# A change to a kernel

A Trainium2 kernel in Tile. Each change is traced through the code before it is run; then its result is given, and at the end why.

## The inputs

From the reference program:

~~~python
D_MODEL = 2048
BATCH = 1
SEQ = 256
DEPTH = 1
GRID_W = 64
CTX_LEN = 256
NORM_EPS = 1e-6
RW_HEADS = 16
RW_HEAD_DIM = 64
RW_WIDTH = RW_HEADS * RW_HEAD_DIM
RW_DECAY_RANK = 96
RW_ICLR_RANK = 96
RW_GATE_RANK = 64
RW_GN_EPS = 64e-5
RW_COLS = 3 * RW_WIDTH + 2 * RW_DECAY_RANK + 2 * RW_ICLR_RANK + RW_GATE_RANK
RW_SPLITS = (RW_WIDTH, 2 * RW_WIDTH, 3 * RW_WIDTH, 3 * RW_WIDTH + 2 * RW_DECAY_RANK,
             3 * RW_WIDTH + 2 * RW_DECAY_RANK + 2 * RW_ICLR_RANK)
GDN_HEADS = 8
GDN_HEAD_DIM = 128
GDN_WIDTH = GDN_HEADS * GDN_HEAD_DIM
GDN_CONV = 5
GDN_CHUNK = 64
GDN_CONV_COLS = 3 * GDN_WIDTH
GDN_AB_COLS = 4 * GDN_HEADS
GATE_COLS = 2 * D_MODEL
IN_SPLITS = (RW_COLS, RW_COLS + GDN_CONV_COLS, RW_COLS + GDN_CONV_COLS + GDN_WIDTH,
             RW_COLS + GDN_CONV_COLS + GDN_WIDTH + GDN_AB_COLS)
N_IN = IN_SPLITS[-1] + GATE_COLS
FFN_HIDDEN = -(-8 * D_MODEL // (3 * 256)) * 256
kernel_name = 'hybrid_rwkv7_gdn_dit_block'
~~~

The reference program's inputs, by name, type and shape:

~~~text
x: float32 [1, 256, 2048]
c: float32 [1, 2048]
ctx: float32 [1, 256, 2048]
c_ctx: float32 [2048]
w_ada: float32 [1, 2048, 12288]
b_ada: float32 [1, 12288]
norm1_w: float32 [1, 2048]
w_in: float32 [1, 2048, 11744]
rw_mu: float32 [1, 3520]
rw_w0: float32 [1, 2, 1024]
rw_w2: float32 [1, 2, 96, 1024]
rw_a0: float32 [1, 2, 1024]
rw_a2: float32 [1, 2, 96, 1024]
rw_g2: float32 [1, 64, 1024]
rw_k_k: float32 [1, 1024]
rw_k_a: float32 [1, 1024]
rw_r_k: float32 [1, 16, 64]
rw_ln_w: float32 [1, 1024]
rw_ln_b: float32 [1, 1024]
gdn_conv_w: float32 [1, 5, 3072]
gdn_a_log: float32 [1, 2, 8]
gdn_dt_bias: float32 [1, 2, 8]
gdn_norm_w: float32 [1, 128]
merge_p_a: float32 [1, 1024, 2048]
merge_p_b: float32 [1, 1024, 2048]
w_out: float32 [1, 2048, 2048]
norm2_w: float32 [1, 2048]
ffn_w_gate_up: float32 [1, 2048, 11264]
ffn_w_down: float32 [1, 5632, 2048]
final_norm_w: float32 [2048]
~~~

## The kernel

This version passes the check below. Parts that the changes do not touch are left out, as marked.

~~~python
import itertools
from contextlib import ExitStack
import numpy as np
import concourse.bacc as bacc
import concourse.bass as bass
import concourse.tile as tile
from concourse import mybir
from concourse.bass_utils import run_bass_kernel_spmd
F32 = mybir.dt.float32
F32R = mybir.dt.float32r
AF = mybir.ActivationFunctionType
ALU = mybir.AluOpType
PSUM = bass.MemoryType.PSUM
DRAM = bass.MemoryType.DRAM
P = 128
D = 2048
KT = D // P
T = 256
HID = 5632
NH = HID // P
NPAIR = 8
NGH = 8
DECAY = 0.6065306597126334
GATES_A, GATES_B = (6, 2, 3, 3, 0, 1, 4, 3), (2, 2, 0, 1, 0, 2, 10, 1)
RANK = dict(cast=-94, lowrank=-64, prepare=59, grams=34, inverse=-56, values=6, scan=-39, begin=196, head_scan=145, head_inverse=100, head_grams=123, decays=137, tokens=77, features=120, gate_out=137, lowrank_out=105, row_tile=486)
LAT = dict(dma=2.04, hop=0.255, own=0.092, grp=32, cg=4, turn=0.17)
LNEXP = "natural_log_exp_and_others"
SIGM = "sigmoid_and_others"
UNIT = 64 * 64 + 64
_C = {}
_n = 0
for _name, _w in (("ident", 128), ("ones", 128), ("bd64", 128), ("rmask", 256),
                  ("low16", 2), ("eye16", 32), ("tri", 256), ("aft", 256), ("past", 256), ("q4", 4), ("q2", 2),
                  ("eps", 1), ("gneps", 1)):
    _C[_name] = (_n, _n + _w)
    _n += _w
NC_COLS = _n
_P = {}
_n = 0
for _name, _w in (("n1", 16), ("n2", 16), ("nf", 16), ("bada", 96), ("mu", 24), ("mu_wa", 4),
                  ("mu_g", 1), ("w0", 16), ("a0", 16), ("kk", 8), ("ka", 8), ("rk", 8),
                  ("lnw", 8), ("lnb", 8), ("conv", 120), ("gnw", 1), ("alog", 1), ("dtb", 1)):
    _P[_name] = (_n, _n + _w)
    _n += _w
NP_COLS = _n
def const_array():
    c = np.zeros((P, NC_COLS), np.float32)
    def put(name, a):
        lo, hi = _C[name]
        c[:, lo:hi] = np.asarray(a, np.float32).reshape(P, hi - lo)
    i = np.arange(P)
    put("ident", np.eye(P))
    put("ones", np.ones((P, P)))
    put("bd64", (i[:, None] // 64) == (i[None] // 64))
    s, t = (i % 64)[:, None], np.arange(64)[None]
# ... lines 56 to 58 left out
    same = (i % 16)[:, None] == np.arange(16)[None]
# ... lines 60 to 70 left out
class Places:
    def __init__(self, pool, arena, *tags):
        self.pool, self.slots, at = pool, {}, 0
        for tag, n, bufs in tags:
            self.slots[tag] = itertools.cycle([arena[:, at + n * i:at + n * i + n] for i in range(bufs)])
            at += n * bufs
    def tile(self, shape, dtype, tag=None, name=None, bufs=1):
        tag = tag or name
        if tag not in self.slots:
            return self.pool.tile(shape, dtype, tag=tag, name=name, bufs=bufs)
        t = next(self.slots[tag])[:, :int(np.prod(shape[1:]))]
        ax = "abcd"[:len(shape) - 1]
        return t.rearrange(f"p ({' '.join(ax)}) -> p {' '.join(ax)}", **dict(zip(ax, shape[1:])))
HOP = LAT['hop']
class Op:
    def __init__(self, lane, cost, call, kind=None):
        self.lane, self.cost, self.call, self.kind = lane, cost, call, kind
class Lane:
    def __init__(self, engine, fixed, each, own, psum=0.0):
        self.engine, self.fixed, self.each, self.own, self.psum = engine, fixed, each, own, psum
# ... lines 91 to 119 left out
def slow(op):
    op.cost += 1.3
    return op
def quad(ops):
    for o in ops:
        o.cost *= 0.5
    return ops
class Loads:
    def __init__(self, queue):
        self.queue, self.free = queue, 0.0
    def __call__(self, out, src, slow=1.0):
        self.queue.dma_start(out, src)
        cost = int(np.prod(out.shape)) * 4 / 360e3 * slow
        self.free = max(self.free, weave.now) + cost
        return self.free + LAT["dma"] - weave.now
class Banks:
    def __init__(self, pool, tag, n):
        self.pool, self.tag, self.free = pool, tag, [0.0] * n
    def tile(self):
        return self.pool.tile([P, 512], F32, tag=self.tag, name=self.tag)
class Weave:
    def __init__(self):
        self.work, self.free, self.done, self.now, self.kind = [], {}, {}, 0.0, "split"
    def add(self, rank, gen, at=None):
        now = self.now
        w = [rank, gen, None, now if at is None else at, None, None]
        self.work.append(w)
        self.step(w, None)
        self.now = now
# ... lines 149 to 163 left out
    def there(self, w):
        x = w[5]
        if isinstance(x, tuple) and isinstance(x[0], Banks):
            return len(x[0].free) >= len(x)
        return bool(x.free) if isinstance(x, Banks) else x in self.done
    def take(self, w):
        x = w[5]
        w[5] = None
        if isinstance(x, tuple) and isinstance(x[0], Banks):
            w[3] = max([w[3]] + [b.free.pop(0) for b in x])
            return [b.tile() for b in x]
        if isinstance(x, Banks):
            w[3] = max(w[3], x.free.pop(0))
            return x.tile()
        w[3] = max(w[3], self.done[x] + HOP)
    def ready(self, *name):
        self.done[name] = self.now
    def release(self, banks):
        banks.free.append(self.now)
# ... lines 183 to 223 left out
def emit(ctx: ExitStack, tc, A, out, dbg=None):
    nc = tc.nc
    V, S, G, Q = nc.vector, nc.scalar, nc.gpsimd, nc.sync
    E = nc.tensor
    global weave
    weave = Weave()
# ... lines 230 to 233 left out
    cst = ent(tc.tile_pool(name="cst", bufs=1))
    wp = ent(tc.tile_pool(name="wp", bufs=2))
    pmm = ent(tc.tile_pool(name="pmm", bufs=3, space=PSUM))
    pa = ent(tc.tile_pool(name="pa", bufs=2, space=PSUM))
    pi = ent(tc.tile_pool(name="pi", bufs=1, space=PSUM))
    psq = ent(tc.tile_pool(name="psq", bufs=2, space=PSUM))
    dpool = ent(tc.tile_pool(name="dpool", bufs=1, space=DRAM))
    C = cst.tile([P, NC_COLS], F32, name="C")
    Q.dma_start(C, A["consts"])
    PR = cst.tile([P, NP_COLS], F32, name="PR")
    Q.dma_start(PR, A["prm"])
    def c_(name):
        return C[:, _C[name][0]:_C[name][1]]
    def p_(name, i=None, rows=P):
        lo, hi = _P[name]
        if i is None:
            return PR[:rows, lo:hi]
        return PR[:rows, lo + i:lo + i + 1]
    ident, ones, bd64 = c_("ident"), c_("ones"), c_("bd64")
# ... lines 253 to 259 left out
    mmb, pab, pib, psb = Banks(pmm, "mm", 3), Banks(pa, "pa", 2), Banks(pi, "pi", 1), Banks(psq, "s", 2)
    def pst(pool, tag, shape=None):
        return pool.tile([P, 512], F32, tag=tag, name=tag)
    mod = cst.tile([P, 96], F32, name="mod")
    NMU = 29
    om = cst.tile([P, NMU], F32, name="om")
    mq = cst.tile([P, NMU, 4], F32, name="mq")
    mc = cst.tile([P, NMU, 2], F32, name="mc")
# ... lines 268 to 273 left out
    omka = cst.tile([P, 8], F32, name="omka")
    V.tensor_scalar(omka, p_("ka"), -1.0, 1.0, ALU.mult, ALU.add)
    scanm = cst.tile([P, 512], mybir.dt.bfloat16, name="scanm")
    V.memset(scanm, 1.0)
    zero = cst.tile([P, 130], F32, name="zero")
# ... lines 279 to 282 left out
    def load_w(src, M, nk, kchunk=8, ks=0):
# ... lines 284 to 286 left out
        for k0, k1 in zip([ks] + ends, ends):
# ... lines 288 to 290 left out
            raw = wpool[-1].tile([P, 8, P], F32, tag="wraw", name="wraw", bufs=1) if len(wpool) > 1 and piece % 4 == 3 else \
                wp.tile([P, 8, P], F32, tag="wraw", name="wraw", bufs=3)
            hi, lo = (pool.tile([P, 8, P], F32R, tag=t, name=t, bufs=2) for t in ("whi", "wlo"))
# ... lines 294 to 301 left out
    def gemm(ps, wt, X, n, first=True, last=True):
        Xh, Xl = X
        for i, (k, hi, lo) in enumerate(wt):
            E.matmul(ps, hi, Xh[:, k, :n], start=first and i == 0, stop=False)
            E.matmul(ps, hi, Xl[:, k, :n], start=False, stop=False)
            E.matmul(ps, lo, Xh[:, k, :n], start=False, stop=last and i == len(wt) - 1)
    def split(hi, lo, src):
        S.copy(hi, src)
        V.tensor_sub(lo, src, hi.bitcast(F32))
    hx_ctx = ExitStack()
    hx = hx_ctx.enter_context(tc.tile_pool(name="hx", bufs=1, side="right"))
    H2 = (hx.tile([P, KT, 2, T], F32R, name="hxh"), hx.tile([P, KT, 2, T], F32R, name="hxl"))
    HX = tuple(t.rearrange("p k a t -> p k (a t)") for t in H2)
    def rms_scale(pool, parts, n, name, keep=False):
        ps = pst(pa, "pa")
        for i, sq in enumerate(parts):
            E.matmul(ps[:, :n], ones, sq, start=i == 0, stop=i == len(parts) - 1)
        r = pool.tile([P, n], F32, tag=name, name=name)
        S.activation(r, ps[:, :n], AF.Ln, bias=eps, scale=1.0 / D)
        if keep:
            two = pst(psq, "s")
            S.activation(two[:, :n], r, AF.Exp, scale=-0.5)
        S.activation(r, r, AF.Exp, scale=-0.5)
        return (two[:, :n], r) if keep else r
    def square_sum(pool, src, acc, first):
        sq = pool.tile([P, T], F32, tag="sq", name="sq", bufs=3)
        S.activation(acc if first else sq, src, AF.Square)
        return sq
    ck = cst.tile([P, KT, 2], F32, name="ck")
    Q.dma_start(ck, A["ck"])
    S.activation(ck, ck, AF.Silu)
    scr = [dpool.tile([2 * 8 * 2 * UNIT], F32, name=f"scr{i}") for i in range(2)]
    tscr = [dpool.tile([2 * 8 * 2 * UNIT], F32, name=f"tscr{i}") for i in range(2)]
    NE = 8
    with tc.tile_pool(name="p0", bufs=1) as p0, \
            tc.manual_schedule(engines={mybir.EngineType.PE, mybir.EngineType.DVE, mybir.EngineType.Activation,
                                        mybir.EngineType.SP}):
        modc = p0.tile([P, 32], F32, name="modc")
        xt = p0.tile([P, KT, T], F32, name="xt")
        ct = p0.tile([P, KT, T], F32, name="ct")
        ckr = p0.tile([P, KT, 2, 16], F32, name="ckr")
        low = [pst(pi, "pi"), pst(pmm, "mm"), pst(psq, "s"), pst(psq, "s"), pst(pmm, "mm"), pst(pa, "pa")]
        LOWS = ((0, P, 512), (P, P, 512), (2 * P, P, 512), (3 * P, 96, 512), (480, P, 512), (608, P, T))
        NL = 736
        aws, lws = {}, {}
        def load_ada(e, c):
            w = aws[e, c] = p0.tile([P, 4, 4, P], F32, tag="aw", name="aw", bufs=6)
            Q.dma_start(w, A["ada_first"][e, :, 4 * c:4 * c + 4])
        def load_low(e):
            lws[e] = [wp.tile([P, 8, P], F32, tag="wraw", name="wraw", bufs=3).rearrange("p k m -> p (k m)")[:, :NL]
                      for _ in range(2)]
            for k in range(2):
                Q.dma_start(lws[e][k], A["w_low"][e, :, k])
# ... lines 355 to 361 left out
        ps = pst(pa, "pa")
        for k in range(KT):
            sq = p0.tile([P, 2, T], F32, tag="sq", name="sq", bufs=4)
# ... lines 365 to 368 left out
        rs = p0.tile([P, 2, T], F32, name="rs")
        S.preload_act_table_set(LNEXP)
        V.tensor_copy(rs.rearrange("p a t -> p (a t)"), ps)
        ps = pst(pa, "pa")
        E.matmul(ps, ones, rs.rearrange("p a t -> p (a t)"), start=True, stop=True)
        S.activation(rs.rearrange("p a t -> p (a t)"), ps, AF.Ln, bias=eps, scale=1.0 / (32 * D))
        S.activation(rs, rs, AF.Exp, scale=-0.5)
        s1 = p0.tile([P, 2, 16], F32, name="s1")
        def ada_part(ps, e, c):
            for i in range(4):
                k = 4 * c + i
                for g in range(4):
                    E.matmul(ps[32 * g:32 * g + 32, 0:P], ckr[:, k].rearrange("p a b -> p (a b)"), aws[e, c][:, i, g],
                             start=k == 0, stop=k == KT - 1)
        def rows_of(e, ps, between):
            rows = p0.tile([P, 2, T], F32, tag="sq", name="rows", bufs=4)[:, 0, 0:P]
# ... lines 385 to 390 left out
            g = slice(2 * e, 2 * e + 2)
            for i, m in enumerate((mod, modc)):
                V.tensor_add(m[:, 0:32].rearrange("p (a k) -> p a k", a=2)[:, :, g], pv[:, :, :, 16 * i],
                             p_("bada")[:, 0:32].rearrange("p (a k) -> p a k", a=2)[:, :, g])
                V.scalar_tensor_tensor(s1[:, i, g], m[:, 16 + 2 * e:18 + 2 * e], 1.0, p_("n1")[:, g], ALU.add, ALU.mult)
            todo = [(src, i, k, m) for k in range(2 * e, 2 * e + 2) for i, (src, m) in enumerate(((xt, mod), (ct, modc)))]
            for src, i, k, m in todo:
                V.scalar_tensor_tensor(src[:, k, :], src[:, k, :], s1[:, i, k:k + 1], rs[:, i], ALU.mult, ALU.mult)
                S.activation(H2[0][:, k, i, :], src[:, k, :], AF.Identity, bias=m[:, k:k + 1])
            for src, i, k, m in todo:
                V.scalar_tensor_tensor(H2[1][:, k, i, :], src[:, k, :], m[:, k:k + 1], H2[0][:, k, i, :].bitcast(F32),
                                       ALU.add, ALU.subtract)
        def low_split(e):
            res = []
            for k in range(2):
                pool = p0 if e % 2 else wp
                hi, lo = (pool.tile([P, 8, P] if pool is wp else [P, NL], F32R, tag=f"{t}{k}" if pool is p0 else t, name=t,
                                    bufs=1 if pool is p0 else 2) for t in ("whi", "wlo"))
                if pool is wp:
                    hi, lo = (t.rearrange("p k m -> p (k m)")[:, :NL] for t in (hi, lo))
                S.copy(hi, lws[e][k])
                V.tensor_sub(lo, lws[e][k], hi.bitcast(F32))
                res.append((hi, lo))
            return res
        def low_products(e, w):
            for ps, (o, m, n) in zip(low, LOWS):
                for k in range(2):
                    gemm(ps[:m, :n], [(2 * e + k, w[k][0][:, o:o + m], w[k][1][:, o:o + m])], HX, n,
                         e == 0 and k == 0, e == NE - 1 and k == 1)
                yield
        TILES = ((0, 0), (2, 2), (2, 2), (2, 2), (1, 3), (2, 2), (1, 3), (1, 2), (2, 2))
        before = None
        for part in range(NE + 1):
            if part < NE:
                ps = pst(pmm, "mm")
            for c in range(2):
                if part + 1 < NE:
                    for i in (2 * c, 2 * c + 1):
                        load_ada(part + 1, i)
                if part < NE:
                    for i in (2 * c, 2 * c + 1):
                        ada_part(ps, part, i)
                if c == 0 and part < NE:
                    w = low_split(part)
                    if part + 1 < NE:
                        load_low(part + 1)
                for _ in itertools.islice(before or (), TILES[part][c]):
                    pass
            if part < NE:
                rows_of(part, ps, before or ())
                before = low_products(part, w)
            else:
                for _ in before:
                    pass
        for t in tscr:
            Q.dma_start(t.rearrange("(p a n) -> p a n", p=P, a=8), zero.unsqueeze(1).to_broadcast([P, 8, 130]))
    def shift(ps, M, j, dst, ctx_part=True):
        n = 512 if ctx_part else T
        yield s.activation(dst[:M, :n], ps[:M, :n], AF.Identity, scale=om[:M, j:j + 1])
        pg = ps[:M, 0:T].rearrange("p (r w) -> p r w", w=64)
        dg = dst[:M, 0:T].rearrange("p (r w) -> p r w", w=64)
        def add(o, i, sc):
            return v.scalar_tensor_tensor(o, i, sc, o, ALU.mult, ALU.add)
        yield add(dg[:, :, 1:64], pg[:, :, 0:63], mq[:M, j, 0:1])
        yield add(dg[:, :, 0:63], pg[:, :, 1:64], mq[:M, j, 1:2])
        yield add(dst[:M, 64:T], ps[:M, 0:T - 64], mq[:M, j, 2:3])
        yield add(dst[:M, 0:T - 64], ps[:M, 64:T], mq[:M, j, 3:4])
        if ctx_part:
            yield add(dst[:M, T + 1:512], ps[:M, T:511], mc[:M, j, 0:1])
            yield add(dst[:M, T:511], ps[:M, T + 1:512], mc[:M, j, 1:2])
    def blocks(t, n):
        a = t[0:16]
        return bass.AP(a.tensor, a.offset, [[1040, n], [64, 16], [1, 16]])
    def unit_rows(t, h, u0, nu):
        a = t[0:16]
        return bass.AP(a.tensor, a.offset + (2 * u0 + h) * UNIT, [[64, 64], [2 * UNIT, nu], [1, 64]])
    def invert(pool, Lt, parts, nu, which, full, fill):
# ... lines 468 to 470 left out
        T0 = pool.tile([P, nu, 64], F32, tag="iv0", name="T0")
        Tx = pool.tile([P, nu, 64], F32, tag="ivx", name="Tx", bufs=2)
# ... lines 473 to 483 left out
        xt = pool.tile([P, 512], F32, tag="XT", name="XT")
        X, TT = (xt[:, i:i + 256].rearrange("p (a b) -> p a b", a=16) for i in (0, 256))
# ... lines 486 to 489 left out
        prod = pool.tile([P, 64], F32, tag="prod", name="prod")
# ... lines 491 to 504 left out
        def N_(h, u):
            return T0[64 * h:64 * h + 64, u, :]
        def Nt_(h, u):
            return Tx[64 * h:64 * h + 64, u, :]
        fours = [(h, u, 32 * b, slice(64 * h + 32 * b, 64 * h + 32 * b + 32)) for u in range(nu) for h in range(2) for b in range(2)]
        Qm = xt[:, :16 * nu].rearrange("p (u c) -> p u c", c=16)
        ps = yield pib
# ... lines 512 to 534 left out
        def out(t, d, h, ps, low):
            rows = slice(64 * h + 32 * d, 64 * h + 32 * d + 32) if low else slice(64 * h + 32 - 32 * d, 64 * h + 64 - 32 * d)
            cols = slice(32 - 32 * d, 64 - 32 * d) if low else slice(32 * d, 32 * d + 32)
            return (s.copy if h else v.tensor_copy)(t[rows, us[d], cols],
                                                    ps[rows, 0:32 * h2].rearrange("p (i c) -> p i c", c=32))
        ps = yield pib
        yield [e.matmul(ps[dst, 32 * i:32 * i + 32], Lt(h, u)[cs, cd], T0[src, u, cs], start=True, stop=True)
               for i, h, u, src, dst, cs, cd in quads]
        qo = pool.tile([P, h2, 32], F32, tag="ivo", name="qo")
# ... lines 544 to 557 left out
    oad = dpool.tile([8, P, T], F32, name="oad")
    abd = dpool.tile([4, 32, P], F32, name="abd")
    gtok = cst.tile([P, 4, 16], F32, name="gtok")
    btok = cst.tile([P, 4, 16], F32, name="btok")
    gct = cst.tile([P, 4, 16], F32, name="gct")
    grow = dpool.tile([2, 16, 512], F32, name="grow")
    egc = cst.tile([P, 4, 16], F32, name="egc")
    eta = cst.tile([P, 4, 16], F32, name="eta")
    egl = cst.tile([P, 4, 16], F32, name="egl")
    sgd_ = dpool.tile([8, P, 4, 512], F32, name="sgd_")
    arp = ent(tc.tile_pool(name="arp", bufs=1))
    arena = arp.tile([P, 9544], F32, name="arena")
    rplaces = (("k", 512, 1), ("r", T, 1), ("t1", 512, 1), ("kd0", 512, 1), ("kd1", 512, 1), ("kkn", 512, 1), ("sg", 512, 1),
               ("ic", 512, 2), ("ei", 520, 1), ("LT", 1024, 2), ("XT", 512, 1), ("prod", 64, 1),
               ("ivo", 256, 1), ("iv0", 1024, 1), ("v", 512, 1), ("gt", T, 1))
    rk_ctx = ExitStack()
    rs = rk_ctx.enter_context(tc.tile_pool(name="rs", bufs=1, reuse_waits="tile"))
    def c3(t):
        return t.rearrange("p (c t) -> p c t", t=64)
    rpool = rs
    rs = Places(rs, arena, *rplaces)
    half = (slice(0, 64), slice(64, 128))
    pr = [{} for _ in range(NPAIR)]
    def turn(src, g0, ng, put):
        ps = yield pab
        yield [e.transpose(ps[:, P * g:P * g + P], src[:, P * (g0 + g):P * (g0 + g) + P], ident) for g in range(ng)]
        for j in range(2):
            yield [put(j, i, ps[half[i], 0:P * ng].rearrange("p (g k) -> p g k", k=P)[:, :, 64 * j:64 * j + 64])
                   for i in range(2)]
        weave.release(pab)
    for b in (pib, mmb, psb, psb, mmb, pab):
        b.free.pop()
    pr[0]["kps"], pr[0]["rps"] = low[4], low[5]
    sgd = rs.tile([64, T], F32, tag="sgd", name="sgd")
    def lowrank_out(p, j, ps, so):
        yield s.activation(so, ps, AF.Sigmoid, bias=p_("w0" if j < 2 else "a0", 8 * (j % 2) + p))
        weave.release(psb)
        yield s.dma_start(sgd_[p, :, j], so)
        yield 2.5
        if j == 3:
            weave.ready("lowrank", p)
    def lowrank():
        yield s.preload_act_table_set(SIGM)
        lin = rs.tile([P, 2, 8, 2, 64], F32, tag="KB", name="lin", bufs=2).rearrange("p a b c d -> p (a b c d)")[:96].rearrange("p (j t) -> p j t", j=4)
        raw = rs.tile([P, 4, 64], F32, tag="Y", name="raw").rearrange("p a b -> p (a b)")[:64]
        ab = rs.tile([P, 512], F32, tag="XT", name="ab")[:32]
        for j, b in ((0, pib), (2, psb), (1, mmb), (3, psb)):
            ps = low[j]
            yield from shift(ps, 96, 24 + j, lin[:, j])
            if j < 2:
                yield s.activation(lin[:, j], lin[:, j], AF.Tanh)
                yield s.copy(raw[32 * j:32 * j + 32], ps[96:P, 0:T])
            if j == 2:
                yield s.copy(ab, ps[96:P])
                Q.dma_start(abd.rearrange("b r t -> r b t"), ab.rearrange("r (b t) -> r b t", b=4))
            weave.release(b)
        out = [rs.tile([P, 8, 2, 64], F32, tag=f"VX{i}", name="lo").rearrange("p a b c -> p (a b c)") for i in range(2)]
        out = [t[:, n:n + 512] for t in out for n in (0, 512)]
        for p in range(NPAIR):
            if p == 2:
                yield from shift(raw, 64, 28, sgd, ctx_part=False)
                yield s.activation(sgd, sgd, AF.Sigmoid)
                yield "prepared", 0, 1
                yield s.preload_act_table_set(SIGM)
            if p % 2 == 0:
                w = wp.tile([P, 8, P], F32, tag="wraw", name="wraw", bufs=3)
                yield dq(w[:96], A["lora"][p // 2])
            for j in (0, 2, 1, 3):
                ps = yield psb
                yield e.matmul(ps, w[:96, 4 * (p % 2) + j], lin[:, j], start=True, stop=True)
                weave.add(RANK['lowrank_out'], lowrank_out(p, j, ps, out[j]))
    def prepare(p):
        o = pr[p]
        if p:
            yield "kgemm", p
        k = rs.tile([P, 512], F32, tag="k", name="k")
        yield from shift(o["kps"], P, 8 + p, k)
        weave.release(mmb)
        if p:
            yield "rgemm", p
        r = rs.tile([P, T], F32, tag="r", name="r")
        yield from shift(o["rps"], P, p, r, ctx_part=False)
        weave.release(mmb if p else pab)
        weave.ready("rdone", p)
        yield "lowrank", NPAIR - 1 if p else 0
        if p < 2:
            yield s.preload_act_table_set(LNEXP)
        kk = rs.tile([P, 512], F32, tag="kkn", name="kkn")
        yield s.activation(kk, k, AF.Square, scale=p_("kk", p))
        ps = yield pab
        yield e.matmul(ps, bd64, kk, start=True, stop=True)
        inv = rs.tile([P, 512], F32, tag="t1", name="inv")
        yield s.activation(inv, ps, AF.Ln, bias=eps)
        weave.release(pab)
        yield s.activation(inv, inv, AF.Exp, scale=-0.5)
        yield v.scalar_tensor_tensor(kk, k, p_("kk", p), inv, ALU.mult, ALU.mult)
        for d in range(2):
            if p:
                yield "grams", p - 1, d
            sg = rs.tile([P, 512], F32, tag="sg", name="sg")
            dq(sg, sgd_[p, :, d, :])
            ic = rs.tile([P, 512], F32, tag="ic", name="ic", bufs=2)
            yield dq(ic, sgd_[p, :, 2 + d, :])
            cs = sg
            ei = rs.tile([P, 8, 65], F32, tag="ei", name="ei")
# ... lines 663 to 666 left out
            else:
                G.memset(ei[:, :, 64:65], 1.0)
                inc, exc, end = ei[:, :, 0:64], ei[:, :, 1:65], ei[:, :, 0:1]
                yield v.tensor_tensor_scan(cs[:, ::-1], scanm, sg[:, ::-1], 0.0, ALU.mult, ALU.add)
            yield s.activation(inc, c3(cs), AF.Exp, scale=-DECAY)
            en = rs.tile([P, 512], F32, tag="t1", name="en")
            yield s.activation(en, cs, AF.Exp, scale=DECAY)
            if not d:
                if p > 1:
                    yield "inverse", p - 2
                if p > 2:
                    yield "scan", p - 3
                o["et"] = et = rs.tile([P, 16], F32, tag="et", name="et", bufs=3)
                o["LT"] = rs.tile([P, 2, 8, 64], F32, tag="LT", name="LT", bufs=2)
            yield v.tensor_copy(et[:, 8 * d:8 * d + 8].unsqueeze(2), end)
            la = o["la", d] = rs.tile([P, 4, 2, P], F32, tag=f"LAl{d}", name="LAl", bufs=3)
            lc = o["lc", d] = rs.tile([P, 4, 2, 64], F32, tag=f"LAc{d}", name="LAc", bufs=3)
            for j, h in enumerate(half):
                yield v.tensor_mul(la[h, :, j, 0:64], c3(kk)[h, 0:4, :], exc[h, 0:4, :])
                yield v.tensor_mul(la[h, :, j, 64:P], c3(r)[h], inc[h, 0:4, :])
                yield v.tensor_mul(lc[h, :, j, :], c3(kk)[h, 4:8, :], exc[h, 4:8, :])
            kd = rs.tile([P, 512], F32, tag=f"kd{d}", name="kd")
            yield v.tensor_scalar(kd, ic, p_("ka", p), omka[:, p:p + 1], ALU.mult, ALU.add)
            yield v.tensor_mul(kd, kd, k)
            if d == 0:
                if p > 2:
                    yield "out", p - 3
                o["kb"] = kb = rs.tile([P, T], F32, tag="bon", name="bon", bufs=3)
# ... lines 695 to 700 left out
            o["ic", d], o["kt", d] = ic, kd
            weave.ready("prepared", p, d)
        yield v.scalar_tensor_tensor(kb, kb, p_("rk", p), r, ALU.mult, ALU.mult)
        weave.ready("keys", p)
        if p + 1 < NPAIR:
            weave.add(10 * p + 10 + RANK['prepare'], prepare(p + 1))
    def grams(p, d):
        o = pr[p]
        yield "prepared", p, d
        LT, la, lc, ic, kt = o["LT"], o["la", d], o["lc", d], o["ic", d], o["kt", d]
        def m4(a, b, rows):
            return rmask[rows, d, a:b].unsqueeze(1).to_broadcast([64 if rows != slice(0, P) else P, 4, b - a])
        p1, p2 = yield pab, pab
        yield quad([e.matmul(ps[h if src is ic else half[1 - j], 64 * c:64 * c + 64], src[h, T + 64 * c:T + 64 * c + 64],
                             lc[h, c, j, :], start=True, stop=True)
                    for c in range(4) for ps, src in ((p1, ic), (p2, kt)) for j, h in enumerate(half)])
        yield v.tensor_mul(LT[:, d, 4:8, :], c3(p1[:, 0:T]), m4(0, 64, slice(0, P)))
        weave.release(pab)
        for j in range(2):
# ... lines 720 to 723 left out
        yield quad([e.matmul(ps[h if src is ic else half[1 - j], P * c:P * c + P], src[h, 64 * c:64 * c + 64], la[h, c, j, :],
                             start=True, stop=True) for c in range(4) for ps, src in ((p1, ic), (p2, kt)) for j, h in enumerate(half)])
        pv = p1.rearrange("p (c t) -> p c t", t=P)
        yield v.tensor_mul(LT[:, d, 0:4, :], pv[:, :, 0:64], m4(0, 64, slice(0, P)))
        weave.ready("LT", p, d)
        pw = p2.rearrange("p (c t) -> p c t", t=P)
        for j in range(2):
# ... lines 731 to 733 left out
        if d == 0:
            o["Pm"] = rs.tile([P, 2, 4, 64], F32, tag="Pm", name="Pm", bufs=3)
        yield v.tensor_mul(o["Pm"][:, d], pv[:, :, 64:P], m4(64, P, slice(0, P)))
        weave.release(pab)
        if d == 0:
            if p > 1:
                yield "scan", p - 2
            o["KB"] = rs.tile([P, 2, 8, 2, 64], F32, tag="KB", name="KB", bufs=2)
        else:
            yield "grams", p, 0
        KB = o["KB"]
        yield from turn(ic, 0, 4, lambda j, i, w: s.copy(KB[half[j], d, i::2, j, :], w))
        yield from turn(kt, 0, 4, lambda j, i, w: s.copy(KB[half[1 - j], d, i::2, j, :], w))
        weave.ready("grams", p, d)
    def inverse(p):
        o = pr[p]
        for d in range(2):
            yield "LT", p, d
        if p:
            yield "inverse", p - 1
        LT = o["LT"]
        N, _, _ = yield from invert(rs, lambda h, u: LT[64 * h:64 * h + 64, u // 8, u % 8, :],
                                    lambda h, d: [(0, LT[64 * h:64 * h + 64, d])], 16, p % 2, False, g)
        for d in range(2):
            yield "grams", p, d
        KB, Pm = o["KB"], o["Pm"]
        p0, p1 = yield pab, pab
        pm = yield pib
        ops = []
        pairs = [(d, c) for d in range(2) for c in range(8)]
        for i, (d, c) in enumerate(pairs):
            ops += [e.matmul((p0, p1)[d][half[1 - j], 64 * c:64 * c + 64], N(j, 8 * d + c), KB[half[j], d, c, j, :],
                             start=True, stop=True) for j in range(2)]
            if i % 2:
# ... lines 768 to 770 left out
        yield quad(ops)
        for d, ps in enumerate((p0, p1)):
            yield [s.copy(KB[half[j], d, :, j, :], c3(ps[half[1 - j]])) for j in range(2)]
            weave.release(pab)
        yield v.tensor_copy(Pm.rearrange("p d c k -> p (d c k)"), pm)
        weave.release(pib)
        weave.ready("inverse", p)
    def values(p):
        o = pr[p]
        yield "vgemm", p
        o["v"] = val = rs.tile([P, 512], F32, tag="v", name="v")
        yield from shift(o["vps"], P, 16 + p, val)
        weave.release(mmb)
        yield "keys", p
        bon = o["kb"]
        ps = yield pab
        yield e.matmul(ps[:, :T], bd64, bon, start=True, stop=True)
        yield v.scalar_tensor_tensor(bon, ps[:, :T], 0.5, val[:, 0:T], ALU.mult, ALU.mult)
        weave.release(pab)
        weave.ready("values", p)
    def scan(p):
        o = pr[p]
        yield "values", p
        if p:
            yield "scan", p - 1
        VX = []
        for i, g0 in enumerate((2, 0)):
            vx = rs.tile([P, 8, 2, 64], F32, tag=f"VX{i}", name="VX")
            yield from turn(o["v"], g0, 2, lambda j, i, w: s.copy(
                vx.rearrange("p (d c) s k -> p d c s k", d=2)[half[1 - j], :, i::2, j, :],
                w.unsqueeze(1).to_broadcast([64, 2, 2, 64])))
            VX.append(vx)
        weave.ready("turned", p)
        yield "inverse", p
        for d in range(2):
            yield "grams", p, d
        LAl, LAc, KB, Pm, et = [o["la", d] for d in range(2)], [o["lc", d] for d in range(2)], o["KB"], o["Pm"], o["et"]
        Y = rs.tile([P, 4, 64], F32, tag="Y", name="Y")
        for n in range(8):
            m = n % 4
            vx, la = (VX[0], LAc) if n < 4 else (VX[1], LAl)
            cm = (m, 3 - m)
            cs_ = tuple(c + 4 * (n < 4) for c in cm)
            both = slice(m, 8 - m, 7 - 2 * m)
            dh = [(d, j, h) for d in range(2) for j, h in enumerate(half)]
            ps = yield psb
            ops = []
            for d, j, h in dh:
# ... lines 819 to 821 left out
            yield ops
            acc = yield psb
            ops = []
            if 0 < n < 7:
# ... lines 826 to 863 left out
        g2 = rs.tile([P, P], F32, tag="gate", name="g2")[:64]
        Q.dma_start(g2, A["g2"][:, P * p:P * p + P])
        ps = yield pab
        yield e.matmul(ps[:, T:], g2, sgd, start=True, stop=True)
        gate = rs.tile([P, T], F32, tag="y3", name="gate")
# ... lines 869 to 871 left out
        y2 = rs.tile([P, T], F32, tag="y2", name="y2")
# ... lines 873 to 876 left out
        yield s.activation(y2, y2, AF.Exp, scale=-0.5)
# ... lines 878 to 885 left out
    gts_ = dpool.tile([40, P, T], F32, name="gts_")
    gate_next = iter(range(40))
    def gate_out(pool, j, ps):
        g = pool.tile([P, T], F32, tag="gt", name="gt")
        yield s.copy(g, ps[:, :T])
        weave.release(mmb)
        Q.dma_start(gts_[j], g)
    def cast(src, i):
        raws = []
        for c in range(2):
            raw = wp.tile([P, 8, P], F32, tag="wraw", name="wraw", bufs=3)
            raws.append((raw, weave.now + dq(raw, src[:, 8 * c:8 * c + 8, :])))
        for c, (raw, at) in enumerate(raws):
# ... lines 899 to 901 left out
            hi, lo = (wp.tile([P, 8, P], F32R, tag=t, name=t) for t in ("whi", "wlo"))
# ... lines 903 to 923 left out
        def choose():
            for i, (what, p, need) in enumerate(todo):
                if need is None or weave.done.get(need, 1e9) <= weave.now:
                    return todo.pop(i)[:2]
        def source(what, p):
            return A["w128"][48 + p if what == "g" else 3 * p + "kvr".index(what) if what in "kvr" else 24 + 3 * p + "KVQ".index(what)]
# ... lines 930 to 969 left out
    class Shared:
        def __init__(self):
            self.arena = Places(None, arena, *gplaces)
        def tile(self, shape, dtype, tag=None, name=None, bufs=1):
            tag = tag or name
            if tag not in shared:
                return self.arena.tile(shape, dtype, tag=tag, name=name)
            own, n, bufs = shared[tag]
            t = rpool.tile(first[own], F32, tag=own, name=name, bufs=bufs)
            if len(first[own]) > 2:
                ax = "abcd"[:len(first[own]) - 1]
                t = t.rearrange(f"p {' '.join(ax)} -> p ({' '.join(ax)})")
            ax = "abcd"[:len(shape) - 1]
            t = t[:, :int(np.prod(shape[1:]))]
            return t.rearrange(f"p ({' '.join(ax)}) -> p {' '.join(ax)}", **dict(zip(ax, shape[1:])))
    gs = Shared()
    hd = [{} for _ in range(NGH)]
    nbtok = cst.tile([P, 4, 16], F32, name="nbtok")
    al = cst.tile([P, 1], F32, name="al")
    ob = gs.tile([P, 8, T], F32, name="ob")
    gorder = ([2, 3, 0, 1], [3, 2, 1, 0])
    TF = []
    def begin():
# ... lines 993 to 995 left out
        l2s = gs.tile([P, 512], F32, tag="l2s", name="sc")
        sp, bet, t0, t1 = (l2s[:, i:i + P] for i in range(0, 512, P))
        t2 = gs.tile([P, 512], F32, tag="row", name="t2")[:, 0:P]
        yield dq(sp, abd.rearrange("b r t -> (b r) t"))
        yield s.activation(bet, sp, AF.Sigmoid)
        yield s.activation(sp, sp, AF.Identity, bias=p_("dtb"))
        yield s.preload_act_table_set(LNEXP)
        yield s.activation(t0, sp, AF.Abs)
        yield s.activation(t0, t0, AF.Exp, scale=-1.0)
# ... lines 1005 to 1021 left out
        ps = yield pab
# ... lines 1023 to 1043 left out
        for i in range(2):
            tf = gs.tile([P, 8, P], F32, name=f"TF{i}")
# ... lines 1046 to 1061 left out
    def l2n(t, n, scale=1.0):
        sq = gs.tile([P, 512], F32, tag="l2s", name="l2s")
        yield s.activation(sq[:, :n], t[:, :n], AF.Square)
        ps = yield pab
        yield e.matmul(ps[:, :n], ones, sq[:, :n], start=True, stop=True)
        yield s.activation(sq[:, :n], ps[:, :n], AF.Ln, bias=eps)
        weave.release(pab)
        yield s.activation(sq[:, :n], sq[:, :n], AF.Exp, scale=-0.5)
        yield v.scalar_tensor_tensor(t[:, :n], t[:, :n], scale, sq[:, :n], ALU.mult, ALU.mult)
    def features(h):
# ... lines 1072 to 1078 left out
        kvq = gs.tile([P, 1280], F32, tag="kvq", name="kvq")
# ... lines 1080 to 1088 left out
    def tokens(h):
# ... lines 1090 to 1095 left out
        o["keg"] = keg = gs.tile([P, 2, 4, P], F32, tag="keg", name="keg")
        o["kta"] = kta = gs.tile([P, 2, 4, P], F32, tag="kta", name="kta")
        o["vt"] = vt = gs.tile([P, 4, P], F32, tag="vt", name="gvt")
        ps = yield pab
# ... lines 1100 to 1102 left out
        ps = yield pab
# ... lines 1104 to 1111 left out
    def decays(h):
# ... lines 1113 to 1117 left out
        for d in range(2):
            col = 8 * d + h
            row = gs.tile([P, 4, P], F32, tag="row", name="row")
            yield dq(row.rearrange("p b t -> p (b t)"), grow[d, 8 * d + h, :].partition_broadcast(P))
            ed = gs.tile([P, 4, P], F32, tag=f"Ed{d}", name="Ed")
# ... lines 1123 to 1126 left out
            if d == 0:
                first = gs.tile([P, T], F32, tag="eq", name="eq")
# ... lines 1129 to 1133 left out
        o["Qe"] = gs.tile([P, 2, T], F32, tag="Qe", name="Qe")
# ... lines 1135 to 1139 left out
    def head_grams(h):
# ... lines 1141 to 1145 left out
        o["LT"] = LT = gs.tile([P, 8, P], F32, tag="LTg", name="LT")
        o["PT"] = PT = gs.tile([P, 2, 2, P], F32, tag=f"PT{h % 2}", name="PT")
        for part in (1, 0):
# ... lines 1149 to 1161 left out
    def head_inverse(h):
# ... lines 1163 to 1169 left out
        LT = o["LT"]
# ... lines 1171 to 1180 left out
        ps = yield pib
        yield [f for b in range(4) for f in
               (e.matmul(ps[64:128, 64 * b:64 * b + 64], LT[0:64, b, 64:128], N64(0, b), start=True, stop=True),
                e.matmul(ps[0:64, 64 * b:64 * b + 64], LT[64:128, 4 + b, 0:64], N64(1, 4 + b), start=True, stop=True))]
        q3 = gs.tile([P, 4, 64], F32, tag="q3", name="q3")
        yield v.tensor_copy(q3.rearrange("p b c -> p (b c)"), ps[:, 0:T])
        yield [f for b in range(4) for f in
               (e.matmul(ps[0:64, T + 64 * b:T + 64 * b + 64], q3[64:128, b, :], T64(1, b), start=True, stop=True),
                e.matmul(ps[64:128, T + 64 * b:T + 64 * b + 64], q3[0:64, b, :], T64(0, 4 + b), start=True, stop=True))]
# ... lines 1190 to 1193 left out
    def head_scan(h):
# ... lines 1195 to 1202 left out
        NW = gs.tile([P, 2, 4, P], F32, tag="NW", name="NW")
# ... lines 1204 to 1210 left out
        O = gs.tile([P, 2, P], F32, tag="O", name="O")
        St = None
        for n in range(4):
# ... lines 1214 to 1218 left out
            Vn = gs.tile([P, 2, P], F32, tag="Vn", name="Vn")
# ... lines 1220 to 1222 left out
            if n < 3:
                ps = yield psb
                yield [e.matmul(ps[:, P * d:P * d + P], kta[:, d, bs[d], :], Vn[:, d, :], start=True, stop=True) for d in range(2)]
                Sn = gs.tile([P, 2, P], F32, tag=f"St{n % 2}", name="St")
# ... lines 1227 to 1248 left out
        y2 = gs.tile([P, T], F32, tag="gy2", name="gy2")
        yield s.activation(y2, Of, AF.Square)
        ps = yield psb
# ... lines 1252 to 1254 left out
        yield s.activation(y2, y2, AF.Exp, scale=-0.5)
# ... lines 1256 to 1260 left out
    def ada_rest():
        yield ("places",)
        yield "out", NPAIR - 1
        kb = [gs.tile([P, 2, 1024], F32, tag="aw", name="aw") for _ in range(2)]
        acc, ws = kb[0][:, 0], [kb[0][:, 1], kb[1][:, 0], kb[1][:, 1]]
        arow = gs.tile([P, T], F32, tag="arow", name="arow")
        def row_tile(i):
            b, k = divmod(i, KT)
            w = ws[i % 3]
# ... lines 1270 to 1287 left out
            weave.add(RANK['row_tile'], row_tile(i))
# ... lines 1289 to 1302 left out
    def merge_rows():
        for n in ("gram", "tok", "decay"):
            yield n, NGH - 1
        Q.dma_start(rows, oad.rearrange("k p t -> p k t"))
# ... lines 1307 to 1322 left out
        weave.tensor = e
        weave.free[e] = 8.0
# ... lines 1325 to 1329 left out
    adp = ad_ctx.enter_context(tc.tile_pool(name="adp", bufs=1, reuse_waits="tile"))
    def scale2():
        def total(b, acc):
            ps = pst(pa, "pa")
            for j in range(4):
                E.matmul(ps[32 * j:32 * j + 32, 0:T], ones[:, 0:32], acc[:, T * j:T * j + T], start=True, stop=True)
            arow = adp.tile([P, T], F32, tag="arow", name="arow")
            V.tensor_copy(arow, ps[:, 0:T])
            for q in range(2):
                E.transpose(ps[:, T + P * q:T + P * q + P], arow[:, P * q:P * q + P], ident)
            for q in range(2):
                o = slice(32 + 8 * b + q, 40 + 8 * b, 2)
                V.tensor_add(mod[:, o], ps[:, T + P * q:T + P * q + P:32], p_("bada")[:, o])
        for b in (4, 5):
            acc = adp.tile([P, 1024], F32, tag="acc", name="acc", bufs=2)
            for k in range(KT):
                w = adp.tile([P, 1024], F32, tag="aw", name="aw", bufs=3)
# ... lines 1347 to 1354 left out
    more = more_ctx.enter_context(tc.tile_pool(name="more", bufs=1, reuse_waits="tile"))
    scale_next = scale2()
    gates_ctx = ExitStack()
    gp = gates_ctx.enter_context(tc.tile_pool(name="gp", bufs=1, reuse_waits="tile", side="right"))
    PA = gp.tile([P, KT, T], F32, name="PA")
    Oa = (gp.tile([P, 8, T], F32R, name="oah"), gp.tile([P, 8, T], F32R, name="oal"))
    for i in range(0, 8, 2):
        split(Oa[0][:, i:i + 2, :], Oa[1][:, i:i + 2, :], rows[:, i:i + 2, :])
    gts = gp.tile([P, 32, T], F32, name="gts")
# ... lines 1364 to 1368 left out
        ps = pst(pmm, "mm")
# ... lines 1370 to 1377 left out
    x1 = x1p.tile([P, KT, T], F32, name="x1")
    ssum = x1p.tile([P, T], F32, name="ssum")
# ... lines 1380 to 1383 left out
    mp = m_ctx.enter_context(tc.tile_pool(name="mp", bufs=1, reuse_waits="tile"))
    M = (mp.tile([P, KT, T], F32R, name="mh"), mp.tile([P, KT, T], F32R, name="ml"))
    for j in range(KT):
        ps = pst(pmm, "mm")
        gemm(ps[:, 0:T], load_w(A["pb"][j], P, 8), Oa, T)
        m = x1p.tile([P, T], F32, tag="m", name="m")
# ... lines 1390 to 1395 left out
    zap = ent(tc.tile_pool(name="zap", bufs=1, reuse_waits="tile", side="right"))
    W4 = zap.tile([P, 2, 4, KT, P], F32R, tag="za", name="w4")
    w4, coming = [], []
    tc.keep_in_program_order(S.preload_act_table_set(LNEXP))
    for j in range(KT):
        ps = pst(pmm, "mm")
# ... lines 1402 to 1406 left out
        for _ in itertools.islice(scale_next, 2 if j in (0, 3, 6, 9, 12) else 1):
            pass
        if j % 3 == 1 and j < 12:
            for c in range(2):
                raw = zap.tile([P, 8, P], F32, tag="wr", name="wr", bufs=2)
# ... lines 1412 to 1425 left out
    with tc.tile_pool(name="fp", bufs=1, reuse_waits="tile") as fp:
        Hf = (fp.tile([P, KT, T], F32R, name="hfh"), fp.tile([P, KT, T], F32R, name="hfl"))
        s2 = x1p.tile([P, 16], F32, name="s2")
        V.scalar_tensor_tensor(s2, mod[:, 64:80], 1.0, p_("n2"), ALU.add, ALU.mult)
        for k in range(KT):
            hb = x1p.tile([P, T], F32, tag="hb", name="hb")
# ... lines 1432 to 1440 left out
        Z = (zap.tile([P, 2, 32, T], F32R, tag="za", name="za"), fp.tile([P, 2, NH - 32, T], F32R, name="zb"))
        cb = x1p.tile([P, 4, 512], F32, name="cb")
        Q.dma_start(cb, A["cvec"].partition_broadcast(P).rearrange("p (a d) -> p a d", a=4))
        graw = x1p.tile([P, 16, 4], F32, name="graw")
        for j in range(NH):
# ... lines 1446 to 1451 left out
            g = fp.tile([P, T], F32, tag="g", name="g", bufs=2)
# ... lines 1453 to 1457 left out
            if 2 <= j < 34:
                for a in range(2):
                    c = (j - 2) // 2
                    i = 2 * (j % 2) + a
                    w = fp.tile([P, 512], F32, tag="aw", name="aw", bufs=3)
# ... lines 1463 to 1481 left out
        for en, by, k0, k1 in ((V, 0, 0, 4), (G, 1, 11, 13), (V, 0, 4, 8), (G, 1, 13, 16), (V, 0, 8, 11)):
            en.tensor_mul(x1[:, k0:k1], x1[:, k0:k1], r[by].unsqueeze(1).to_broadcast([P, k1 - k0, T]))
            Q.dma_start(out[:, k0:k1, :], x1[:, k0:k1, :])
def layouts(x, c, ctx, c_ctx, w_ada, b_ada, norm1_w, w_in, rw_mu, rw_w0, rw_w2, rw_a0, rw_a2,
# ... lines 1486 to 1489 left out
    def tok(a):
        return np.ascontiguousarray(np.asarray(a, f).T.reshape(KT, P, T).transpose(1, 0, 2))
    def cols(w, idx, m=P):
        w = np.asarray(w, f)
        K = w.shape[0]
        out = np.empty((len(idx), P, K // P, m), f)
        for i, s in enumerate(idx):
            out[i] = w[:, s:s + m].reshape(K // P, P, m).transpose(1, 0, 2)
        return out
    def pp(a):
        return np.asarray(a, f).reshape(-1, P).T
    A = {}
    A["consts"] = const_array()
    prm = np.zeros((P, NP_COLS), f)
    def put(name, a):
        lo, hi = _P[name]
        a = np.asarray(a, f)
        prm[:a.shape[0], lo:hi] = a
# ... lines 1508 to 1524 left out
    for name, a in (("alog", gdn_a_log), ("dtb", gdn_dt_bias)):
        put(name, np.tile(np.pad(np.asarray(a[0], f).reshape(16, 1), ((0, 16), (0, 0))), (4, 1)))
# ... lines 1527 to 1530 left out
    wa = np.asarray(w_ada[0], f)
# ... lines 1532 to 1560 left out
def kernel(**inputs):
    arrays = layouts(**{k: np.asarray(v) for k, v in inputs.items()})
    nc = bacc.Bacc("TRN2", target_bir_lowering=False, num_devices=1, dynamic_dma_scratch_size=1024)
    A = {k: nc.dram_tensor(k, a.shape, F32, kind="ExternalInput").ap() for k, a in arrays.items()}
    out = nc.dram_tensor("out", (P, KT, T), F32, kind="ExternalOutput").ap()
    with tile.TileContext(nc, schedule_with_timeline_sim=True) as tc, ExitStack() as ctx:
        emit(ctx, tc, A, out)
    r = run_bass_kernel_spmd(nc, [arrays], core_ids=[0])
    o = r.results[0]["out"]
    return np.ascontiguousarray(o.transpose(1, 0, 2).reshape(D, T).T).reshape(1, T, D)
~~~

## The check

Each version is built for the chip and then run in the instruction-level simulator with its race detector on. The run must end, and the outputs must be finite and agree with the reference within bounds. A version can fail by a data race, a semaphore race, a deadlock, NaN or inf, wrong values, a read of memory that it has not written, or a refusal by the build. The simulator fills memory that was never written with NaN and refuses most reads of bytes that still belong to an earlier tile. Tile gives a tile its slot at its first write; tiles of one tag take their slots in the order in which the code first writes them, while other ready work may be reordered; a deadlock over slots is found when the kernel is built.

## Change 1, to the kernel above

~~~diff
--- before.py
+++ after.py
@@ -598,15 +598,23 @@
             weave.ready("lowrank", p)
     def lowrank():
         yield s.preload_act_table_set(SIGM)
-        lin = rs.tile([P, 2, 8, 2, 64], F32, tag="KB", name="lin", bufs=2).rearrange("p a b c d -> p (a b c d)")[:96].rearrange("p (j t) -> p j t", j=4)
+        flat = lambda t: t.rearrange("p a b c -> p (a b c)")
+        ll = flat(rs.tile([P, 2, 8, 2, 64], F32, tag="KB", name="ll", bufs=2).rearrange("p a b c d -> p a (b c) d"))[:96]
+        ll = ll.rearrange("p (j t) -> p j t", j=4)
+        lh = [flat(rs.tile([P, 4, 2, P], F32, tag=f"LAl{i}", name="lh", bufs=3))[:96].bitcast(F32R) for i in range(2)]
+        lh = [t[:, n:n + 512] for t in lh for n in (0, 512)]
+        wh = [flat(rs.tile([P, 2, 8, 64], F32, tag="LT", name="wh")) for _ in range(2)][1:]
+        wh += [rs.tile([P, 16, 64], F32, tag="ivx", name="wh", bufs=2).rearrange("p a b -> p (a b)")]
         raw = rs.tile([P, 4, 64], F32, tag="Y", name="raw").rearrange("p a b -> p (a b)")[:64]
         ab = rs.tile([P, 512], F32, tag="XT", name="ab")[:32]
         for j, b in ((0, pib), (2, psb), (1, mmb), (3, psb)):
             ps = low[j]
-            yield from shift(ps, 96, 24 + j, lin[:, j])
+            yield from shift(ps, 96, 24 + j, ll[:, j])
             if j < 2:
-                yield s.activation(lin[:, j], lin[:, j], AF.Tanh)
+                yield s.activation(ll[:, j], ll[:, j], AF.Tanh)
                 yield s.copy(raw[32 * j:32 * j + 32], ps[96:P, 0:T])
+            yield s.copy(lh[j], ll[:, j])
+            yield v.tensor_sub(ll[:, j].bitcast(F32R), ll[:, j], lh[j].bitcast(F32))
             if j == 2:
                 yield s.copy(ab, ps[96:P])
                 Q.dma_start(abd.rearrange("b r t -> r b t"), ab.rearrange("r (b t) -> r b t", b=4))
@@ -622,9 +630,16 @@
             if p % 2 == 0:
                 w = wp.tile([P, 8, P], F32, tag="wraw", name="wraw", bufs=3)
                 yield dq(w[:96], A["lora"][p // 2])
+                hi = wh[p // 2 % 2][:96].rearrange("p (j c) -> p j c", j=8).bitcast(F32R)
+                lo = w[:96].bitcast(F32R)
+                for n in (0, 4):
+                    yield s.copy(hi[:, n:n + 4], w[:96, n:n + 4])
+                    yield v.tensor_sub(lo[:, n:n + 4], w[:96, n:n + 4], hi[:, n:n + 4].bitcast(F32))
             for j in (0, 2, 1, 3):
                 ps = yield psb
-                yield e.matmul(ps, w[:96, 4 * (p % 2) + j], lin[:, j], start=True, stop=True)
+                i = 4 * (p % 2) + j
+                yield [e.matmul(ps, a, x, start=n == 0, stop=n == 2)
+                       for n, (a, x) in enumerate(((hi[:, i], lh[j]), (hi[:, i], ll[:, j].bitcast(F32R)), (lo[:, i], lh[j])))]
                 weave.add(RANK['lowrank_out'], lowrank_out(p, j, ps, out[j]))
     def prepare(p):
         o = pr[p]
~~~

### Trace

1. The diff, hunk by hunk.
- Hunk 1a: `lin` becomes `ll` (tag "KB", bufs=2, [96, 4, 512]). `lh` is new: one tile each of tags "LAl0" and "LAl1" (bufs=3), cut into four [96, 512] float32r views. `wh` is new: one "LT" arena view and one pool tile of tag "ivx" (bufs=2).
- Hunk 1b: after each `shift`, ScalarE copies `ll[:, j]` into `lh[j]`, and VectorE writes the remainder in place through a float32r view.
- Hunk 2a: on even p, the loaded `w` ("wraw") is split into `hi` (in `wh[p // 2 % 2]`) and `lo` (in place in `w`).
- Hunk 2b: one fp32 matmul becomes three float32r matmuls into the same `psb` bank.

2. Shapes. `ll`: [P,2,8,2,64] rearranged to `p a (b c) d` is [P,2,16,64], which `flat` makes [P,2048]; `j=4` gives [96,4,512]. `lh`: [P,4,2,128] flattens to 1024 columns, so lh[0], lh[1] lie in LAl0 and lh[2], lh[3] in LAl1. `wh[0]`: [P,2,8,64] is 1024 columns. `wh[1]`: [P,16,64] is 1024 columns, the size of `Tx` with nu = 16. `hi` is [96,8,128], matching `w[:96]`. All consistent.

3. The arena cycle for "LT". `rplaces` has `("LT", 1024, 2)`, and `Places.tile` calls `next` on a cycle. The comprehension takes place 0 and place 1 and keeps place 1, so the cycle is back at place 0. `prepare(0)` takes place 0 and `prepare(1)` place 1 as before, provided `lowrank` reaches this line with an even count or simply advances it by two; two calls keep the parity in any order. If `prepare(0)` took its LT first, `wh[0]` would be place 0; it cannot, since it waits for `"lowrank", 0`, which follows this line. Does `grams(1)` overwrite place 1 while `hi` is live? `prepare(1)` has `yield "lowrank", NPAIR - 1`, so all of lowrank's matmuls are traced earlier. The places sum: 512+256+512·5+1024+520+2048+512+64+256+1024+512+256 = 9544, equal to the arena, unchanged. Clean.

4. The weight loop by hand. p=0: `hi` = wh[0], columns n=0 and n=4 split, i = j in 0..3. p=1: same `hi`, i = 4..7. p=2: wh[1] (first write of the "ivx" tile). p=4: wh[0] again, overwriting after the reads of p=0, 1 in trace order. p=6: wh[1], last read at p=7. Every `hi[:, i]` and `lo[:, i]` is written by the split before its matmul. `s.copy` reads `w` before `tensor_sub` overwrites it, and the subtraction needs `hi`, so the two are ordered by a true dependency.

5. Accumulation flags. `start=n == 0, stop=n == 2`: one group per bank, full 128 partitions by 512 columns. The products are hi·lh + hi·ll + lo·lh, the same three terms as `gemm`. The first matmul clears the bits, the next two add. The values come out to the precision of the other gemms.

6. Activation split. For j in (0, 2, 1, 3): `shift` finishes `ll[:, j]`, Tanh for j < 2, then `s.copy(lh[j], ...)`, then the subtraction. All four j are done before the p loop, so nothing is read unwritten. The neighbours on ScalarE are Tanh and copies; Copy is in every table set, so no extra load matters. Both VectorE inputs start at partition 0, so the quadrant hang does not arise.

7. Slots of "LAl0" and "LAl1" (bufs=3). `lh` holds one slot of each until the last matmul at p=7. `prepare(0)` runs meanwhile and takes a second slot for `la` at d=0 and d=1. `prepare(1)` waits for lowrank's end. At most two of three slots are live during lowrank. First writes: `lh` before p=0's matmuls, `la` after `"lowrank", 0`. After release, pairs 0, 1, 2 fill three slots as before. No cycle. One detail: `o["la", d]` reads in `scan` touch entries `la[h, :, j]` that `prepare` writes for each j on half h only. The matmuls in `grams` read `la[h, c, j, :]`, the written half. The reads in `scan` are left out. If `scan` read the unwritten halves, the passing version would have met NaN or stale bytes already on pair 0, so a new earlier tenant adds nothing.

8. Slots of "ivx" (bufs=2). `wh[1]` is written at p=2, after `yield "prepared", 0, 1`, and released after p=7. `inverse(0)` waits for `"LT", 0, d`, then `invert` calls `pool.tile(... tag="ivx", name="Tx", bufs=2)`. Its first write may come before or after that of `wh[1]`. With one Tx, two slots serve both. Whether `invert` takes a second "ivx" tile is in lines left out; `bufs=2` allows it. Should it do so, the third tile waits for a release: either the first Tx, or `wh[1]`. Does lowrank's remainder wait on `inverse(0)`? It needs `psb`, `wraw`, the `out` tiles and `wh`. `psb` is released by `lowrank_out`; the printed invert lines use `pib`. If both Tx tiles were first written before `wh[1]`, then `wh[1]` waits for one release inside `invert`, which depends on `pib` and LT(0), not on lowrank p ≥ 2. If `wh[1]` is first, a second Tx needs lowrank's end while engines run in order; that hazard depends on unseen lines and on the scheduler's reordering, and the printed lines show a single Tx.

9. "KB" and "wraw". `ll` keeps the tag, size and lifetime of `lin`; `grams(0)` takes the second slot. `w` lives exactly as long as before, now with a VectorE write; three slots, shared with `cast`, release no later than the same matmuls.

10. Operand legality. float32r matmul operands are produced by `s.copy` and `tensor_sub` with a float32r output, the pattern of `split`. New is that the tiles are declared F32 and viewed by `bitcast(F32R)`, and that `ll` and `w` have earlier fp32 writers (`shift`, the DMA). The last writer of every byte the matmul reads has a float32r output: `ll[:, j]` by the subtraction, `lo` by both halves n=0, 4. The DMA destination is `w[:96]` as F32, so no cast on a hardware queue; by the Trainium skill, "DMA: Bandwidth & Descriptors", a DMA casts when the source dtype differs from the destination's, and a float32r destination always casts. Whether the build judges every writer of a location or only the last, the Trainium skill does not say. K=96, M=128, N=512 fit one bank. The in-place subtraction has identical input and output patterns, a full overlap with two inputs, so no two-port mode splits it.

11. Space. No new tag; every tile fits its tag's existing size. No growth.

12. Weighing. No certain fault is found. Possible: a build refusal over float32r views of fp32-written tiles (step 10) and a slot deadlock on "ivx" (step 8); both rest on unseen behaviour. The riskiest printed access is `hi` in LT place 1 against pair 1's LT, closed by `yield "lowrank", NPAIR - 1 if p else 0`. The version is expected to pass.

Verdict before the run: it passes the check (chance of passing: 66 in 100).

### Result

The version deadlocked.

~~~text
DeadlockException: Deadlock detected!
Tile g2_4919 (needed by I-4920, InstDMACopy from kernel.py::880) is waiting for a slot of tag 'gate' of pool 'rs' (bufs=1); all of that tag's slots are held by g2_3325.
Tile VX_2465 (needed by I-2483, InstTensorCopy from kernel.py::118) is waiting for a slot of tag 'VX0' of pool 'rs' (bufs=1); all of that tag's slots are held by lo_1709.
Tile s_2499 (needed by I-2503, InstMatmult from kernel.py::118) is waiting for a slot of tag 's' (without tag= or offset=, a tile's tag is its name) of pool 'psq' (bufs=2); all of that tag's slots are held by s_2475, s_2489.
Tile wraw_2551 (needed by I-2552, InstDMACopy from kernel.py::131) is waiting for a slot of tag 'wraw' (without tag= or offset=, a tile's tag is its name) of pool 'wp' (bufs=3); all of that tag's slots are held by wraw_2363, wraw_2443, wraw_2445.
If the tiles on a line above must be live at the same time, raise bufs= for their tag or give some of them another tag.
  line 1581, in kernel: with tile.TileContext(nc, schedule_with_timeline_sim=True) as tc, ExitStack() as ctx:
~~~

## Trying a fix

The second line holds the root: `VX_2465`, wanted by I-2483, waits for tag 'VX0' (bufs=1), held by `lo_1709`. `lo` is `lowrank`'s staging, written by every `lowrank_out` to the last pair; `VX` is `scan`'s. `scan(0)` waits only for "values", 0, which `prepare(0)` leads to after "lowrank", 0. The splits of `w` add work to `lowrank`, and `scan(0)` is now traced while `lo` has later uses. Those activations likely stand behind the `VX` copy on ScalarE, so `lo` is never released. The waits for 's', 'wraw' and 'gate' are likely the queues behind it. A repair can order `scan(0)` after the last `lowrank_out`. `prepare(1)` has that wait already; placing it before the `VX` tiles keeps the tags and sizes.

~~~diff
--- before.py
+++ after.py
@@ -809,4 +809,6 @@
         if p:
             yield "scan", p - 1
+        else:
+            yield "lowrank", NPAIR - 1
         VX = []
         for i, g0 in enumerate((2, 0)):
~~~

All uses of `lo` are now traced before the first `VX` write, so the slot can be released. `lowrank` waits for "prepared", 0, 1 and for banks, never for `scan`, so no cycle arises in the weave, and no space is added. The wait also covers `raw` against `Y`. What remains is the 'ivx' slot held by `wh[1]` beside `inverse(0)`, should left-out lines take a second tile, and the legality of the float32r views. Neither appears in the message. Chance of passing: 77 in 100.

The patched version was refused by the build.

~~~text
DOES NOT COMPILE: [INTERNAL_ERROR] [NCC_INLA001] Unhandled exception with message: === BIR verification failed ===
Reason: Instruction output is consumed by FP32r matmult I-1767 but is not rounded to FP32r
Instruction: I-1396
Opcode: Activation
Instruction Source: (Activation: I-1396)Source Kernel "kernel:"File "kernel.py",line 118
Output index: 0
Argument AP:
Access Pattern: [[9544,128],[1,512]]
Offset: 0
Memory Location: {arena_1351}@SB<0,41920>(128x38176)#Internal DebugInfo: <arena_1351||[128, 9544]>
[cut]
~~~

### A second try, on top of the first

The deadlock is gone: the kernel is now scheduled, and a fault that it hid shows. The compiler says that I-1396, an Activation writing 512 columns of `arena` at offset 0, feeds the float32r matmul I-1767 without rounding. Offset 0 is the place of "k" in `rplaces`, likely `prepare(0)`'s `shift`. The matmul reads `wh[0]`, the second "LT" place of the same `arena`, which starts thousands of columns further on. The writers are thus judged by the whole memory location, not by the bytes read. The message is cut after this instruction, but `ll` and `w` share the slip: `shift` and the load write them as fp32 first. Here every float32r operand needs a tile with float32r writers only. The third slots of "LAl0" and "LAl1" stand free until `prepare(1)`, "KB" can hold the remainders, and `shift` can write into the idle places "kd0" and "kd1".

~~~diff
--- before.py
+++ after.py
@@ -600,20 +600,21 @@
         yield s.preload_act_table_set(SIGM)
         flat = lambda t: t.rearrange("p a b c -> p (a b c)")
-        ll = flat(rs.tile([P, 2, 8, 2, 64], F32, tag="KB", name="ll", bufs=2).rearrange("p a b c d -> p a (b c) d"))[:96]
+        ll = rs.tile([P, 2, 8, 2, 64], F32R, tag="KB", name="ll", bufs=2).rearrange("p a b c d -> p (a b c d)")[:96]
         ll = ll.rearrange("p (j t) -> p j t", j=4)
-        lh = [flat(rs.tile([P, 4, 2, P], F32, tag=f"LAl{i}", name="lh", bufs=3))[:96].bitcast(F32R) for i in range(2)]
+        lh = [flat(rs.tile([P, 4, 2, P], F32R, tag=f"LAl{i}", name="lh", bufs=3))[:96] for i in range(2)]
         lh = [t[:, n:n + 512] for t in lh for n in (0, 512)]
-        wh = [flat(rs.tile([P, 2, 8, 64], F32, tag="LT", name="wh")) for _ in range(2)][1:]
-        wh += [rs.tile([P, 16, 64], F32, tag="ivx", name="wh", bufs=2).rearrange("p a b -> p (a b)")]
+        hi, lo = (flat(rs.tile([P, 4, 2, P], F32R, tag=f"LAl{i}", name="wh", bufs=3))[:96].rearrange("p (j c) -> p j c", j=8)
+                  for i in range(2))
         raw = rs.tile([P, 4, 64], F32, tag="Y", name="raw").rearrange("p a b -> p (a b)")[:64]
         ab = rs.tile([P, 512], F32, tag="XT", name="ab")[:32]
         for j, b in ((0, pib), (2, psb), (1, mmb), (3, psb)):
             ps = low[j]
-            yield from shift(ps, 96, 24 + j, ll[:, j])
+            lin = rs.tile([P, 512], F32, tag=f"kd{j % 2}", name="lin")[:96]
+            yield from shift(ps, 96, 24 + j, lin)
             if j < 2:
-                yield s.activation(ll[:, j], ll[:, j], AF.Tanh)
+                yield s.activation(lin, lin, AF.Tanh)
                 yield s.copy(raw[32 * j:32 * j + 32], ps[96:P, 0:T])
-            yield s.copy(lh[j], ll[:, j])
-            yield v.tensor_sub(ll[:, j].bitcast(F32R), ll[:, j], lh[j].bitcast(F32))
+            yield s.copy(lh[j], lin)
+            yield v.tensor_sub(ll[:, j], lin, lh[j].bitcast(F32))
             if j == 2:
                 yield s.copy(ab, ps[96:P])
@@ -631,6 +632,4 @@
                 w = wp.tile([P, 8, P], F32, tag="wraw", name="wraw", bufs=3)
                 yield dq(w[:96], A["lora"][p // 2])
-                hi = wh[p // 2 % 2][:96].rearrange("p (j c) -> p j c", j=8).bitcast(F32R)
-                lo = w[:96].bitcast(F32R)
                 for n in (0, 4):
                     yield s.copy(hi[:, n:n + 4], w[:96, n:n + 4])
@@ -640,5 +639,5 @@
                 i = 4 * (p % 2) + j
                 yield [e.matmul(ps, a, x, start=n == 0, stop=n == 2)
-                       for n, (a, x) in enumerate(((hi[:, i], lh[j]), (hi[:, i], ll[:, j].bitcast(F32R)), (lo[:, i], lh[j])))]
+                       for n, (a, x) in enumerate(((hi[:, i], lh[j]), (hi[:, i], ll[:, j]), (lo[:, i], lh[j])))]
                 weave.add(RANK['lowrank_out'], lowrank_out(p, j, ps, out[j]))
     def prepare(p):
~~~

Each float32r operand now lies in a tile written only by float32r outputs, and none lies in `arena`. "LAl0" and "LAl1" hold `lh`, `wh` and pair 0's `la`, three of three; `prepare(1)` asks only after `lowrank`. "ivx" and "LT" are untouched, and no tag grows. `prepare(0)` reaches "kd0" after "lowrank", 0, when `lin` is done. The risks are a changed order of the weave exposing another slot cycle, and a compiler rule on mixed types within a tag. Chance of passing: 77 in 100.

The patched version passed the check.

The run confirms the cure of both build faults; it was not on a chip. It does not prove that `ll` and `w` needed separate mending: only `arena` was named. "written by every `lowrank_out`" is too broad: the "VX0" tile holds `out[0]` and `out[1]`, so only j = 0 and 1 write it. "All uses of `lo` are now traced before the first `VX` write" says more than the wait does: `weave.ready("lowrank", p)` is called for j = 3 alone. That the outputs of j = 0 and 1 come earlier rests on how the weave orders its generators, in lines left out. Given up are the alternating buffers: `hi` and `lo` now have one tile each for all weight pieces. A separate tag for `lo` is another place, space permitting.

## Why change 1 failed

A one-slot tag cannot pass to its next tenant while the first has later uses. The message reports this wait. It becomes a deadlock when those later uses in turn stand behind the waiting write; that they did so in an engine's order is inferred, since the message does not print the queues. The printed waits of `scan(0)` are the same before and after the change, so before it `lowrank` can have been kept ahead of `scan(0)` only by the weave's modelled timing.

For p = 2 to 7 the change gives 72 matmuls instead of 24, and three weight splits; the cost lines are left out.

The second fault comes from the compiler: it counted an unrounded write against a float32r matmul although, by the printed places, that write lies at other columns of the operand's memory location.

On a chip. The build stops while the instructions are being ordered, so no program exists and nothing reaches a chip.

The trace in hindsight. No step visited tag "VX0". Step 8 came closest: "It needs `psb`, `wraw`, the `out` tiles and `wh`." It then tested `psb` and `wh`, and only against `inverse(0)`, and passed over the `out` tiles as if they had no rival. The printed `scan` shows that rival. Steps 7 to 9 checked the tags that the diff names, not the old ones that `lowrank` holds while its schedule shifts.

Step 9's "release no later than the same matmuls" holds for the last use of `w`, but it does not show that those matmuls can run; in the message all three "wraw" slots are held. Step 12's riskiest access, `hi` in the second "LT" place, was misplaced as a question of overwriting.

Step 10 foresaw a float32r refusal and left open whether every writer counts. The second run answers in part: a writer elsewhere in the same location counts. Whether an fp32 write that is later replaced byte for byte also counts stays open. The "ivx" fear of step 8 did not come true: the first patched version still had `wh[1]` in "ivx", and it was ordered without a deadlock before the compiler refused it.

To carry over. When a change adds work to a generator that borrows pool tags from later stages, list every tag it holds, untouched ones included, and find for each next tenant a wait, its own or one that it inherits, that covers the generator's last use of the tag. A one-slot tag whose next tenant is traced by a concurrent generator without such a wait is protected from a deadlock only by the modelled timing, where the engines' order is fixed and the holder's later uses can come to stand behind the waiting write. Give float32r operands tiles that only float32r outputs write, not views of a shared fp32 arena.
